# A change to a kernel

A Trainium2 kernel in raw Bass. Each change is traced through the code before it is run; then its result is given, and at the end why.

## The inputs

From the reference program:

~~~python
D_MODEL = 2048
BATCH = 1
SEQ = 256
DEPTH = 1
DEC_BATCH = 1
DEC_SEQ = 64
PAST_LEN = 256
CHUNK = 64
Q_BLOCK = 128
ATT_HEADS = 8
ATT_HD = 64
ATT_WIDTH = ATT_HEADS * 2 * ATT_HD
ROPE_DIM = ATT_HD // 4
ROPE_THETA = 500000.0
SSM_WIDTH = D_MODEL - ATT_WIDTH
SSM_P = 16
SSM_GROUPS = SSM_WIDTH // SSM_P
SSM_N = 64
DT_MIN = 0.001
DT_MAX = 0.1
IN_WIDTH = 3 * ATT_WIDTH + SSM_WIDTH
PEER_HEADS = 8
PEER_KEYS = 128
PEER_EXPERTS = PEER_KEYS * PEER_KEYS
PEER_QDIM = 256
PEER_HALF = PEER_QDIM // 2
PEER_TOPK = 16
PEER_BLOCK = 128
EPS = 1e-6
NEG_INF = -1e30
kernel_name = 'hymba_diffattn_s5_peer_stream_step'
~~~

The reference program's inputs, by name, type and shape:

~~~text
x_prompt: float32 [1, 256, 2048]
x_sample: float32 [1, 64, 2048]
cache_k: float32 [1, 1, 256, 8, 2, 64]
cache_v: float32 [1, 1, 256, 8, 128]
state_ssm_re: float32 [1, 1, 64, 64]
state_ssm_im: float32 [1, 1, 64, 64]
norm1_g: float32 [1, 2048]
w_in: float32 [1, 2048, 4096]
q_norm_g: float32 [1, 64]
k_norm_g: float32 [1, 64]
lambda_q1: float32 [1, 64]
lambda_k1: float32 [1, 64]
lambda_q2: float32 [1, 64]
lambda_k2: float32 [1, 64]
subln_g: float32 [1, 128]
ssm_a_re: float32 [1, 64, 64]
ssm_a_im: float32 [1, 64, 64]
ssm_log_dt: float32 [1, 64]
ssm_b_re: float32 [1, 64, 64, 16]
ssm_b_im: float32 [1, 64, 64, 16]
ssm_c_re: float32 [1, 64, 16, 64]
ssm_c_im: float32 [1, 64, 16, 64]
ssm_d: float32 [1, 1024]
w_glu: float32 [1, 1024, 1024]
b_glu: float32 [1, 1024]
w_out: float32 [1, 2048, 2048]
norm2_g: float32 [1, 2048]
w_peer_q: float32 [1, 2048, 2048]
peer_keys: float32 [1, 8, 2, 128, 128]
peer_u: float32 [1, 16384, 2048]
peer_v: float32 [1, 16384, 2048]
~~~

## The kernel

This version passes the check below. Parts that the changes do not touch are left out, as marked.

~~~python
import math
import numpy as np
import concourse.bass as bass
from concourse import mybir
from contextlib import ExitStack
F32 = mybir.dt.float32
F32R = mybir.dt.float32r
BF16 = mybir.dt.bfloat16
U32 = mybir.dt.uint32
I32 = mybir.dt.int32
ALU = mybir.AluOpType
ACT = mybir.ActivationFunctionType
AX = mybir.AxisListType
P = 128
D = 2048
T_PROMPT, T_SAMPLE = 256, 64
T = T_PROMPT + T_SAMPLE
TILES = [(0, 128), (128, 128), (256, 64)]
NT = len(TILES)
DC = D // P
COLS = 512
# ... lines 22 to 24 left out
SSM_W, SSM_P, GROUPS, SSM_N = 1024, 16, 64, 64
GP = GROUPS // 2
STEP = 8
CH_PROMPT, CH_SAMPLE = T_PROMPT // STEP, T_SAMPLE // STEP
CH = CH_PROMPT + CH_SAMPLE
# ... lines 30 to 35 left out
SLOTS = 4
SECTIONS = 4
SEC = PK // SECTIONS
TOK = T // SEC
LOW = -3.0e38
TWO_PI = (6.28125, 0.0019350051879882812, 3.0199159819e-07)
N_IN, N_GLU, N_OUT, N_PQ = 32, 4, 16, 16
B_IN, B_GLU = 0, N_IN
B_OUT = B_GLU + N_GLU
B_PQ = B_OUT + N_OUT
B_EXP = B_PQ + N_PQ
U_BLK, V_BLK = range(2)
def build(nc, io):
    ctx = ExitStack()
    def sb(name, shape, dt=F32):
        return ctx.enter_context(nc.sbuf_tensor(name, shape, dt))
    def sem(name):
        return ctx.enter_context(nc.semaphore(name))
    with ctx:
# ... lines 55 to 59 left out
            arena = front.enter_context(nc.sbuf_tensor("arena", [P, ARENA], F32))
            small = front.enter_context(nc.sbuf_tensor("small", [P, 960], F32))
        with ExitStack() as front:
            xT = front.enter_context(nc.sbuf_tensor("xT", [P, DC, T], F32))[:, :, :]
        with ExitStack() as front:
            front.enter_context(nc.sbuf_tensor("arena_before_xn2T", [P, 12288], F32))
            xn2T = front.enter_context(nc.sbuf_tensor("xn2T", [P, DC, T], F32))[:, :, :]
            front.enter_context(nc.sbuf_tensor("arena_before_gates", [P, 23184 - 17408], F32))
            gates_T = front.enter_context(nc.sbuf_tensor("gates_T", [P, 2, T], F32))
        experts = sb("experts", [P, 29120])
        x_parts = sb("x_parts", [P, 2, DC, T], F32R)
        w_parts = sb("w_parts", [P, 4, 2, 512], F32R)
        h_parts = sb("h_parts", [P, 2, 2, T], F32R)
        psum = ctx.enter_context(nc.psum_tensor("psum", [P, 8, COLS], F32))
# ... lines 74 to 80 left out
        def at(word, *dims):
            n = math.prod(dims)
            assert word + n <= ARENA, (word, dims)
            r = arena[:, word:word + n]
            if len(dims) == 2:
                return r.rearrange("p (a b) -> p a b", a=dims[0])
            if len(dims) == 3:
                return r.rearrange("p (a b c) -> p a b c", a=dims[0], b=dims[1])
            return r
        def spread(ap, *shape):
            return ap.broadcast_to(list(shape))
        g1, g2 = stat(DC), stat(DC)
# ... lines 93 to 104 left out
        proj = at(5120, 4, NT, 1024)
        sq_full = at(17408, D)
        WX = [at(17408, GP, 128), at(21504, GP, 128)]
# ... lines 108 to 142 left out
        Y = at(17408, STEP * 1024)
        y_tok = at(14336, NT, 1024)
        z_tok = at(17408, NT, 1024)
        bglu = at(20480, 1024)
# ... lines 147 to 168 left out
        GM = ex(10240, SEC * T).rearrange("p (i t) -> p i t", i=SEC)
        acc = ex(20480, DC * T).rearrange("p (a b) -> p a b", a=DC)
        oneB = [ex(25600 + 640 * i, 640, BF16).rearrange("p (a b) -> p a b", a=TOK) for i in range(2)]
        oneA = [ex(26880 + 480 * i, 480, BF16).rearrange("p (a b) -> p a b", a=3) for i in range(2)]
        eqA = ex(27840, 160, BF16).rearrange("p (a b) -> p a b", a=TOK)
        iT, jT = ex(28000, 160, BF16), ex(28160, 160, BF16)
        gpart = ex(28320, 480, BF16).rearrange("p (a b) -> p a b", a=3)
        gsum = ex(28800, TOK * SEC)
        x3 = ex(0, NT * D).rearrange("p (a b) -> p a b", a=NT)
        def a_block(s):
# ... lines 179 to 188 stand in the diff
            yT_tr y_hi y_lo glu_mm glu_b glu_s s_ready mix_tr mix_hi mix_lo x_re out_mm out_x bg
            ssq2 var2 std2 xn2 tr2 xn2T keys x_hi pq_mm qT sc_mm sc_out gmx gex picks pick_tr pickT
            x_lo w_hi w_lo w_used one eq gs_mm gs_out h_g e_w g_lo g_hi e_o e_acc x_sv x_bk fin_tr fin y_out dve act pool rec""".split()
        S = {n: sem(n) for n in names}
        class Chain:
            def __init__(self, eng, name):
# ... lines 195 to 204 left out
        CONSTS = [(ident[:, :], io["ident"]), (g1, io["norm1_g"]), (g2, io["norm2_g"]),
# ... lines 206 to 214 left out
        def _(sp):
            for n, (t0, r) in enumerate(TILES):
                sp.dma_start(x_tok[0:r, n, :], io["x"][t0:t0 + r, :]).then_inc(S[f"x{n}"], 16)
            def turn(source, first, base, i, free=True):
                for s in range(SLOTS):
                    src = io[source][bass.ds(i * SLOTS + (first + s), 1)].rearrange("o p n -> (o p) n")
                    if free:
                        sp.wait_ge(S["w_lo"], i * (4 * SLOTS) + 4 * (base + s - SLOTS + 1))
                    sp.dma_start(ring[:, s, :], src).then_inc(S[f"slot{s}"], 16)
            sp.wait_ge(S["x2"], 16)
            turn("w_in", 0, B_IN, 0, free=False)
# ... lines 226 to 231 stand in the diff
                turn("w_in", 0, B_IN, i)
            turn("w_glu", 0, B_GLU, 0)
            sp.wait_ge(S["qk_ready"], NT)
# ... lines 235 to 240 stand in the diff
            sp.wait_ge(S["qkT"], 12)
            sp.wait_ge(S["u_saved"], 16 * NT)
            sp.dma_start(ckT, io["cache_k"]).then_inc(S["cache"], 16)
            for b in range(2):
                sp.dma_start(cv[:, b, :], io["cache_v"][b * P:(b + 1) * P, :]).then_inc(S["cache"], 16)
            sp.wait_ge(S["pv"], NT * HEADS)
# ... lines 247 to 251 left out
            for half in range(2):
                cc = slice(512 * half, 512 * (half + 1))
                sp.wait_ge(S["y_gl"], 8 * (half + 1))
                sp.dma_start(io["y_tmp"].rearrange("(c i) n -> c i n", i=STEP)[:, :, cc],
                               Y[0:CH, :].rearrange("p (i n) -> p i n", i=STEP)[:, :, cc]).then_inc(S["y_save"], 16)
                sp.wait_ge(S["hc"], 1)
                sp.wait_ge(S["y_save"], 16 * (half + 1))
                for n, (t0, r) in enumerate(TILES):
                    sp.dma_start(y_tok[0:r, n, cc], io["y_tmp"][t0:t0 + r, cc]).then_inc(S[f"y_in{half}"], 16)
            sp.dma_start(bglu, io["b_glu"].partition_broadcast(P)).then_inc(S["bg"], 16)
# ... lines 262 to 266 left out
            with sp.Fori(0, N_OUT // SLOTS) as i:
                turn("w_out", 0, B_OUT, i)
            turn("w_pq", 0, B_PQ, 0)
            sp.wait_ge(S["out_x"], 12)
            for n, (t0, r) in enumerate(TILES):
                sp.dma_start(io["x_tmp"][t0:t0 + r, :], x2[0:r, n, :]).then_inc(S["x_sv"], 16)
            with sp.Fori(1, N_PQ // SLOTS) as i:
                turn("w_pq", 0, B_PQ, i)
# ... lines 275 to 288 left out
        def _(pool):
            pool.wait_ge(S["x2"], 16)
            for dst, src in S5IN:
                pool.dma_start(dst, src).then_inc(S["s5in"], 16)
            def low_parts(first, end):
                with pool.Fori(first // SLOTS, end // SLOTS) as i:
                    for k in range(SLOTS):
                        for q in range(4):
                            pool.wait_ge(S["w_hi"], i * (4 * SLOTS) + (4 * k + q + 1))
                            pool.tensor_tensor(w_parts[:, q, 1, :], ring[:, k, 512 * q:512 * (q + 1)], w_parts[:, q, 0, :].bitcast(F32),
                                               ALU.subtract).then_inc(S["w_lo"], 1)
            low_parts(B_IN, B_IN + N_IN)
            pool.wait_ge(S["in_out"], 8 * NT)
# ... lines 302 to 314 left out
            pool.tensor_tensor(CA[0], CA[0], tmp_ca[0], ALU.subtract).then_inc(S["ca"], 1)
# ... lines 316 to 321 left out
            pool.tensor_tensor(CA[1], tmp_ca[0], tmp_ca[1], ALU.subtract).then_inc(S["ca"], 1)
# ... lines 323 to 337 left out
        def _(act):
            chain = Chain(act, "act")
            for dst, src in CONSTS:
                act.dma_start(dst, src).then_inc(S["consts"], 16)
            for n, (t0, r) in enumerate(TILES):
                act.wait_ge(S[f"x{n}"], 16)
                act.activation(sq_full[0:r, :], x_tok[0:r, n, :], ACT.Square, accum_out=ssq[0:r, n:n + 1]).then_inc(S["ssq"], 1)
                act.wait_ge(S["ssq"], n + 1)
# ... lines 346 to 357 stand in the diff
                for b in range(1, 4):
                    high(0, block + b)
                    if b < 3:
                        high_rows(b + 1, *rows)
            def high(i, b, turn=SLOTS):
                k = b % SLOTS
                act.wait_ge(S[f"slot{k}"], i * (16 * turn // SLOTS) + 16 * (b // SLOTS + 1))
                for q in range(4):
                    if not (isinstance(i, int) and i == b == 0):
# ... lines 367 to 373 stand in the diff
            act.activation(prm[:, 2, :], prm[:, 2, :], ACT.Exp).then_inc(S["s5exp"], 1)
            act.wait_ge(S["s5dt"], 1)
            act.activation(sm_[0], sm_[0], ACT.Exp).then_inc(S["s5exp"], 1)
            act.wait_ge(S["s5dt"], 2)
            act.activation(sm_[1], sm_[1], ACT.Sin).then_inc(S["s5sin"], 1)
            act.activation(sm_[2], sm_[2], ACT.Sin).then_inc(S["s5sin"], 1)
            def evac_in(i, c2):
# ... lines 381 to 387 stand in the diff
                    evac_in(0, 0)
            with act.Fori(1, 3) as i:
                for b in range(8):
                    high(i, b, 8)
                    if b == 0:
                        evac_in(i - 1, 1)
# ... lines 394 to 407 left out
            for n, (t0, r) in enumerate(TILES):
                for j in range(4):
                    act.wait_ge(S["qk_tr"], 4 * n + j + 1)
                    act.activation(qkT[:, 4 * j:4 * j + 4, t0:t0 + r],
                                   bank((4 * n + j) % 8).rearrange("p (a b) -> p a b", a=4)[:, :, 0:r], ACT.Copy).then_inc(S["qkT"], 1)
            keys_of = [128, 256, 320]
            def products_out(parity):
                act.wait_ge(S["k7mm"], parity + 1)
                act.activation(k7.rearrange("p (g c n) -> p c g n", c=2, n=SSM_P)[:, parity],
                               bank(5).rearrange("p (g n) -> p g n", g=GP), ACT.Copy).then_inc(S["k7out"], 1)
            def weights_T(u):
                n, h = divmod(u, HEADS)
# ... lines 420 to 424 left out
                src = bank(4).rearrange("p (a b) -> p a b", a=4)
                act.activation(wT[:, u % 2, 0:full, 0:r], src[:, 0:full, 0:r], ACT.Copy).then_inc(S["wT"], 1)
                if kk % P:
                    act.activation(wT[0:64, u % 2, full, 0:r], src[0:64, full, 0:r], ACT.Copy).then_inc(S["wT_part"], 1)
            for u in range(NT * HEADS):
                n, h = divmod(u, HEADS)
# ... lines 431 to 442 left out
            for k in range(8):
                act.wait_ge(S["ug_tr"], k + 1)
                act.activation(UG[:, 8 * k:8 * k + 8, :], bank(k, 320).rearrange("p (a b) -> p a b", a=8), ACT.Copy).then_inc(S["ug"], 1)
            for q in range(16):
# ... lines 447 to 449 left out
                act.activation(WTs[:, q % 2, :], bank(6 + q % 2), ACT.Copy).then_inc(S["wt"], 1)
# ... lines 451 to 453 left out
                    act.activation(hv[0:r, 0:HEADS], hv[0:r, 0:HEADS], ACT.Sqrt).then_inc(S["ostd"], 1)
            for q in range(16):
                act.wait_ge(S["y_mm"], q + 1)
                dst = Y[0:CH, :].rearrange("p (j g n) -> p g j n", j=STEP, g=GROUPS)
                for g4 in range(4):
                    ins = act.activation(dst[:, 8 * (q // 2) + 2 * g4 + q % 2], psum[0:CH, q % 8, 128 * g4:128 * g4 + 128].rearrange("p (j n) -> p j n", j=STEP),
# ... lines 460 to 468 stand in the diff
            for c in range(2):
                for n, (t0, r) in enumerate(TILES):
# ... lines 471 to 477 stand in the diff
            high(0, B_PQ)
            for n, (t0, r) in enumerate(TILES):
                act.wait_ge(S["out_x"], 9 + n + 1)
                act.activation(xn2[0:r, n, :], x2[0:r, n, :], ACT.Square, accum_out=ssq[0:r, n:n + 1]).then_inc(S["ssq2"], 1)
                act.wait_ge(S["ssq2"], n + 1)
# ... lines 483 to 489 stand in the diff
                    act.activation(qT[:, 4 * c + k, :], bank(4 * (c % 2) + k, T), ACT.Copy).then_inc(S["qT"], 1)
            def scores_out(c):
                for n, (t0, r) in enumerate(TILES):
                    act.wait_ge(S["sc_mm"], NT * c + n + 1)
                    act.activation(sc[0:r, n, COLS * c:COLS * (c + 1)], psum[0:r, 4 * (c % 2) + n, :], ACT.Copy).then_inc(S["sc_out"], 1)
            for b in range(4, N_PQ):
                high(0, B_PQ + b)
# ... lines 497 to 502 left out
            def gelu(s, i, k):
                act.wait_ge(S["w_used"], i * 16 + 4 * (a_block(s) + k + 1))
                act.activation(H[:, bass.ds(i * 4 + k, 1), :].rearrange("p o t -> p (o t)"), bank(k % 2, T),
# ... lines 506 to 508 left out
            for s in range(SECTIONS):
# ... lines 510 to 513 left out
                def gelus(i, first, first_k=0):
                    for k in range(first_k, SLOTS):
                        high(i, a + first + k)
                        gelu(s, i + (-1 if k == 0 else 0), first + (k - 1) % SLOTS)
# ... lines 518 to 546 left out
        def _(dve):
            chain = Chain(dve, "dve")
            def tt(out, a, b, op):
                return dve.tensor_tensor(out, a, b, op)
            def var_of(dst, src, n):
                return dve.tensor_scalar(dst, src, 1.0 / n, EPS, ALU.mult, ALU.add)
            def norm_rows(src, dst, ssq_s, var_s, std_s, xn_s):
                for n, (t0, r) in enumerate(TILES):
                    dve.wait_ge(S[ssq_s], n + 1)
                    var_of(var[0:r, n:n + 1], ssq[0:r, n:n + 1], D).then_inc(S[var_s], 1)
                for n, (t0, r) in enumerate(TILES):
# ... lines 558 to 585 stand in the diff
            chain(tt(nlam, lam2[:, 1:2], lam2[:, 0:1], ALU.subtract))
            chain(dve.tensor_scalar(nlam, nlam, -LAM_INIT, None, ALU.add))
            are, aim, dt = prm[:, 0, :], prm[:, 1, :], prm[:, 2, :]
            mag, half, full = sm_[0], sm_[1], sm_[2]
            ang, cosv, den, nr, cr, ci, ta, tb = sm_[3:11]
            dve.wait_ge(S["s5exp"], 1)
            tt(mag, dt, are, ALU.mult).then_inc(S["s5dt"], 1)
# ... lines 593 to 596 left out
            for part in TWO_PI:
                chain(dve.scalar_tensor_tensor(ang, tb, -part, ang, ALU.mult, ALU.add))
# ... lines 599 to 619 left out
            chain(tt(ci, ci, ta, ALU.subtract))
            chain(tt(ci, ci, den, ALU.mult))
            def times(outr, outi, ar, ai, br, bi, tmp):
                chain(tt(outr, ar, br, ALU.mult))
                chain(tt(tmp, ai, bi, ALU.mult))
                chain(tt(outr, outr, tmp, ALU.subtract))
# ... lines 626 to 633 left out
            for k in range(1, 9):
                chain(dve.tensor_copy(PWR[:, 8 - k, :], AJR[:, k - 1, :]))
                chain(dve.tensor_copy(PWI[:, 8 - k, :], AJI[:, k - 1, :]))
            def per_channel(ap):
                return spread(ap.unsqueeze(2), P, GP, SSM_P)
            def grp(ap):
# ... lines 640 to 645 stand in the diff
            def steps(ap):
                return spread(ap.rearrange("p j g -> p g j").unsqueeze(3), *four)
            def chans(ap):
                return spread(grp(ap).unsqueeze(2), *four)
            qr, qi, br, bi = steps(PWR[:, 1:9, :]), steps(PWI[:, 1:9, :]), chans(bbar[0]), chans(bbar[1])
            for w, x, y, op in ((WX[0], br, bi, ALU.subtract), (WX[1], bi, br, ALU.add)):
# ... lines 652 to 657 stand in the diff
            chain(dve.tensor_copy(a8r[:, 0:32], AJR[:, 7, :]))
            chain(dve.tensor_copy(a8r[:, 32:64], AJR[:, 7, :]))
# ... lines 660 to 666 stand in the diff
                sq = sq_head[0:r, :].rearrange("p (k h d) -> p k h d", k=2, d=HD)
                heads = (r, 2, 16, HD)
                def per_head(ap):
                    return spread(ap[0:r, :].rearrange("p (k h) -> p k h", k=2).unsqueeze(3), *heads)
                chain(tt(sq, v, v, ALU.mult))
                chain(dve.tensor_reduce(hs[0:r, :], sq_head[0:r, :].rearrange("p (g d) -> p g d", d=HD), AX.X, ALU.add))
# ... lines 673 to 678 left out
                a, b = v[:, :, :, 0:8], v[:, :, :, 8:16]
                cosr = spread(rope[0:r, n, 0:8].unsqueeze(1).unsqueeze(1), *half)
                sinr = spread(rope[0:r, n, 8:16].unsqueeze(1).unsqueeze(1), *half)
                m = [rt[0:r, k, :].rearrange("p (k h d) -> p k h d", k=2, d=8) for k in range(4)]
                for k, (e, f) in enumerate(((a, cosr), (b, sinr), (b, cosr), (a, sinr))):
                    chain(tt(m[k], e, f, ALU.mult))
# ... lines 685 to 690 stand in the diff
                r = TILES[n][1]
                dve.wait_ge(S["pv"], u + 1)
                dve.tensor_copy(o_tok[0:r, n, 128 * h:128 * h + 128], psum[0:r, 6 + u % 2, 0:128]).then_inc(S["o_out"], 1)
            dve.wait_ge(S["mask"], 16)
            dve.wait_ge(S["k_out"], 16 * NT)
            units = NT * HEADS
            for u in range(units + 3):
                scores, weights = u < units, 1 <= u <= units
                if scores:
                    n = u // HEADS
                    r, kk, b = TILES[n][1], keys_of[n], u % 2
                    dst, src = sm[u % 3][0:r, :, 0:kk], psum[0:r, 2 * b:2 * b + 2, 0:kk]
# ... lines 703 to 705 left out
                    if n < 2:
                        tt(dst, src, spread(mask[0:r, n:n + 1, 0:kk], r, 2, kk), ALU.add).then_inc(S["s_sm"], 1)
                    else:
                        dve.tensor_copy(dst, src).then_inc(S["s_sm"], 1)
# ... lines 710 to 715 left out
                if scores:
                    dve.wait_ge(S["s_sm"], u + 1)
                    chain.add(dve.tensor_reduce(mx[0:r, b, :], dst, AX.X, ALU.max))
# ... lines 719 to 757 left out
            for ri in range(2):
                for b in range(3):
                    k = min(12, GP - 12 * b)
                    chain(dve.tensor_copy(FS[:, :, 32 * ri + 12 * b:32 * ri + 12 * b + k].rearrange("p c g -> p g c"),
                                          bank(3 * ri + b, 40 * k).rearrange("p (g c) -> p g c", g=k)))
# ... lines 763 to 787 left out
                carried(HP[:, g + 1, 0, :] if g < 3 else HP[:, g, SEG, :], HP[:, g, SEG, :], HP[:, g, 0, :],
                        AR[:, SEG - 1, :], AN[:, SEG - 1, :], t1[:, 0, :], t2[:, 0, :])
            dve.sem_inc(S["hp"], 1)
            inner = (P, 3, SEG - 1, 2 * GP)
            carried(HP[:, 1:4, 1:SEG, :], HP[:, 1:4, 1:SEG, :], spread(HP[:, 1:4, 0:1, :], *inner),
                    spread(AR[:, 0:SEG - 1, :].unsqueeze(1), *inner), spread(AN[:, 0:SEG - 1, :].unsqueeze(1), *inner), far1, far2)
# ... lines 794 to 823 stand in the diff
                chain.wait()
                for k in range(count):
                    chain.add(dve.max_index(index_of(k)[:, 0:8], value_of(k)[:, 0:8], values(k)))
                    chain.add(dve.match_replace(rest_of(k), value_of(k)[:, 0:8], values(k), LOW))
                chain.wait()
                for k in range(count):
# ... lines 830 to 834 left out
            for c in range(4):
                for n, (t0, r) in enumerate(TILES):
                    dve.wait_ge(S["sc_out"], NT * c + n + 1)
                    at_c = slice(HC * n + 4 * c, HC * n + 4 * c + 4)
# ... lines 839 to 841 left out
            for n, (t0, r) in enumerate(TILES):
# ... lines 843 to 849 left out
                tt(gate[0:r, n, :].rearrange("p (h k) -> p h k", h=PH), fv[0:r], spread(fv[0:r, :, 0:1], r, PH, TOPK),
                   ALU.subtract).then_inc(S["gmx"], 1)
# ... lines 852 to 870 left out
            for n, (t0, r) in enumerate(TILES):
                for k, dst in enumerate((gT, iT, jT)):
                    chain(dve.tensor_copy(dst[:, t0:t0 + r], psum[:, 4 + n, 128 * k:128 * k + r]))
            chain(dve.tensor_copy(gpart[:, 0, :], gT))
            chain(tt(grest, gT, gpart[:, 0, :], ALU.subtract))
            chain(dve.tensor_copy(gpart[:, 1, :], grest))
            chain(tt(grest, grest, gpart[:, 1, :], ALU.subtract))
# ... lines 878 to 893 left out
            def gates_out(s, i, k):
                three = psum[:, 2 + 2 * (k % 2):4 + 2 * (k % 2), 0:TOK // 2 * 3 * SEC].rearrange("p b (t c i) -> p b t i c", t=TOK // 2, c=3)
                dst = GM[:, :, bass.ds(i * (4 * TOK) + k * TOK, TOK)].rearrange("p i (b t) -> p b t i", b=2)
                dve.wait_ge(S["gs_mm"], i * 4 + (SEC * s + k + 1))
                dve.tensor_reduce(dst, three, AX.X, ALU.add).then_inc(S["gs_out"], 1)
            def group(s, i, k, first=False):
                one_hots(s, i, k, not (first and s == 0 and k < 2))
                if not (first and k == 0):
                    gates_out(s, i + (-1 if k == 0 else 0), (k - 1) % 4)
            def parts(s, half, i, k, free=True):
                h = H[:, bass.ds(i * 8 + k, 1), :].rearrange("p o t -> p (o t)")
                hi, lo = h_parts[:, k % 2, 0, :], h_parts[:, k % 2, 1, :]
                done = SEC * (2 * s + half) + k + 1
                if half == 0:
                    g = GM[:, bass.ds(i * 8 + k, 1), :].rearrange("p o t -> p (o t)")
                    tt(h, h, g, ALU.mult).then_inc(S["e_w"], 1)
                    dve.wait_ge(S["e_w"], i * 8 + (SEC * s + k + 1))
                if free:
                    dve.wait_ge(S["w_used"], i * 16 + (4 * b_block(s, half) + 2 * (k - 1)))
                dve.tensor_scalar(hi, h, 1.0, None, ALU.mult).then_inc(S["g_hi"], 1)
                dve.wait_ge(S["g_hi"], i * 8 + done)
                tt(lo, h, hi.bitcast(F32), ALU.subtract).then_inc(S["g_lo"], 1)
            for s in range(SECTIONS):
                for k in range(4):
                    group(s, 0, k, first=True)
# ... lines 919 to 924 left out
                for k in range(8):
                    parts(s, 0, 0, k, k >= 2)
                with dve.Fori(1, SEC // 8) as i:
                    for k in range(8):
                        parts(s, 0, i, k)
                for half in range(2):
                    if half == 0:
                        parts(s, 1, 0, 0)
                    for k in range(8):
# ... lines 934 to 938 left out
                        if s == 0:
                            dve.tensor_copy(a, bank(k, T)).then_inc(S["e_acc"], 1)
                        else:
                            tt(a, bank(k, T), a, ALU.add).then_inc(S["e_acc"], 1)
                    if half == 0:
                        for k in range(1, 8):
                            parts(s, 1, 0, k)
                        with dve.Fori(1, SEC // 8) as i:
                            for k in range(8):
                                parts(s, 1, i, k)
            dve.wait_ge(S["x_bk"], 16 * NT)
            for n, (t0, r) in enumerate(TILES):
                for j in range(4):
                    dve.wait_ge(S["fin_tr"], 4 * n + j + 1)
                    xx = x3[0:r, n, COLS * j:COLS * (j + 1)]
                    tt(xx, psum[0:r, (4 * n + j) % 8, :], xx, ALU.add).then_inc(S["fin"], 1)
        @block.tensor
        def _(pe):
            def transposes(src_of, ready, tr, out, quads, extra=0):
                for n, (t0, r) in enumerate(TILES):
                    pe.wait_ge(S[ready], n + 1)
                    for j in range(quads):
# ... lines 961 to 963 left out
                        for k in range(4):
                            ins = pe.transpose(psum[:, m % 8, 128 * k:128 * k + r], src_of(n, r, 4 * j + k), ident[0:r, 0:r])
                        ins.then_inc(S[tr], 1)
            def rows_T(j, src_of, ready, tr, out):
                for n, (t0, r) in enumerate(TILES):
                    m = NT * j + n
                    if ready:
                        pe.wait_ge(S[ready], n + 1)
                    if m >= 4:
                        pe.wait_ge(S[out], m - 3)
                    for k in range(4):
                        ins = pe.transpose(psum[:, 4 + m % 4, 128 * k:128 * k + r], src_of(n, r, 4 * j + k), ident[0:r, 0:r])
                    ins.then_inc(S[tr], 1)
            def rows_ahead(b, lo_s, *rows):
                if b == 0:
                    rows_T(0, *rows)
# ... lines 980 to 986 stand in the diff
                        if ahead and c == q == 0:
                            ahead(dc // 4)
                        pe.wait_ge(S["w_lo"], i * (4 * chunks * per_chunk) + (4 * (g0 + c * per_chunk) + dc + 1))
# ... lines 990 to 1000 stand in the diff
                            ins.then_inc(S["w_used"], 1)
                        else:
                            pe.wait_ge(S[mm], i * (NT * chunks) + NT * (c + 1))
                            pe.sem_inc(S["w_used"], 1)
            pe.wait_ge(S["consts"], ALL_CONSTS)
# ... lines 1006 to 1013 stand in the diff
            def scores(u):
                n, h = divmod(u, HEADS)
                (t0, r), kk = TILES[n], keys_of[n]
                if u >= 2:
                    pe.wait_ge(S["s_sm"], u - 1)
                if u == 2 * HEADS:
                    pe.wait_ge(S["cache"], 48)
                for c in range(2):
                    hp = slice(64 * c, 64 * c + 64)
                    q, out = qkT[hp, h, t0:t0 + r], psum[0:r, 2 * (u % 2) + c, :]
# ... lines 1024 to 1031 left out
            def weights_T(u):
# ... lines 1033 to 1038 left out
                for k, w in enumerate(key_blocks(n)):
                    ins = pe.transpose(psum[0:w, 4, 128 * k:128 * k + r], sm[u % 3][0:r, 0, 128 * k:128 * k + w], ident[0:r, 0:r])
                ins.then_inc(S["w_tr"], 1)
            def values(u):
                (n, h), b = divmod(u, HEADS), u % 2
# ... lines 1044 to 1049 left out
                for k, w in enumerate(blocks):
                    if n < 2:
                        v = proj[0:w, 3, k, 128 * h:128 * h + 128]
                    else:
                        v = cv[0:w, k, 128 * h:128 * h + 128] if k < 2 else proj[0:w, 3, 2, 128 * h:128 * h + 128]
                    ins = pe.matmul(psum[0:r, 6 + b, 0:128], wT[0:w, b, k, 0:r], v, start=k == 0, stop=k == len(blocks) - 1)
                ins.then_inc(S["pv"], 1)
            units = NT * HEADS
            def s5_products(u):
                parity, part = divmod(u, units // 2)
                pr = slice(64 * parity, 64 * parity + 64)
                if u == units // 2:
                    pe.wait_ge(S["k7out"], 1)
                for gp in range(3 * part, min(3 * part + 3, GP)):
                    out = psum[:, 5, 16 * gp:16 * gp + 16]
                    pe.matmul(out, WX[0][pr, gp, :], bcin[pr, 2, 16 * gp:16 * gp + 16], start=True, stop=False)
                    ins = pe.matmul(out, WX[1][pr, gp, :], nci[pr, 16 * gp:16 * gp + 16], start=False, stop=True)
# ... lines 1067 to 1082 left out
            for k in range(8):
                pe.wait_ge(S["xg"], k + 1)
                for j in range(8):
                    ins = pe.transpose(psum[:, k, CH * j:CH * (j + 1)], Xg[0:CH, k % 2, 128 * j:128 * (j + 1)], ident[0:CH, 0:CH])
                ins.then_inc(S["ug_tr"], 1)
            pe.wait_ge(S["ug"], 8)
            def state_matrices(q):
                if q >= 2:
                    pe.wait_ge(S["wt"], q - 1)
                for k in range(4):
                    ins = pe.transpose(psum[:, 6 + q % 2, 128 * k:128 * k + 128], WX[k % 2][:, 2 * q + k // 2, :], ident[:, :])
                ins.then_inc(S["wt_tr"], 1)
            def state_inputs(q):
                pe.wait_ge(S["wt"], q + 1)
                for k in range(8):
                    gp, ri, par = 2 * q + k // 4, (k // 2) % 2, k % 2
                    ins = pe.matmul(psum[64 * par:64 * par + 64, 3 * ri + gp // 12, CH * (gp % 12):CH * (gp % 12) + CH],
# ... lines 1100 to 1110 left out
            def own_inputs(q, k):
                g = 8 * (q // 2) + 2 * k + q % 2
                pe.matmul(psum[0:CH, q % 8, 128 * k:128 * k + 128], UG[:, g, :], Tg[:, :, g, :], start=k == 0, stop=False)
# ... lines 1114 to 1118 left out
            for q in range(16):
                if q >= 8:
                    pe.wait_ge(S["y_gl"], q - 7)
                for k in range(4):
# ... lines 1123 to 1125 left out
                    pr, gp = slice(64 * (g % 2), 64 * (g % 2) + 64), g // 2
                    out = psum[0:CH, q % 8, 128 * k:128 * k + 128]
# ... lines 1128 to 1131 left out
            def y_ahead(b):
                pe.wait_ge(S[f"y_in{b}"], 16 * NT)
                rows_T(b, lambda n, r, dc: y_tok[0:r, n, 128 * dc:128 * (dc + 1)], None, "yT_tr", "y_lo")
                pe.wait_ge(S["y_lo"], NT * (b + 1))
            dense(0, B_GLU, 2, 2, "glu_mm", "glu_b", first=True, ahead=y_ahead)
            pe.wait_ge(S["glu_b"], 6)
            pe.wait_ge(S["o_ready"], NT)
            dense(0, B_OUT, 4, 4, "out_mm", "out_x", first=True, ahead=lambda b: rows_ahead(
                b, "mix_lo", lambda n, r, dc: (o_tok if dc < 8 else z_tok)[0:r, n, 128 * (dc % 8):128 * (dc % 8) + 128],
                "s_ready" if b else "o_ready", "mix_tr", "mix_lo"))
            pe.wait_ge(S["out_x"], 12)
            def product(out, q, column, moving, start, stop):
                c = slice(column, column + 128)
                pe.matmul(out, w_parts[:, q, 0, c], moving(0), start=start, stop=False)
                pe.matmul(out, w_parts[:, q, 0, c], moving(1), start=False, stop=False)
                return pe.matmul(out, w_parts[:, q, 1, c], moving(0), start=False, stop=stop)
            def key_scores(c):
                pe.wait_ge(S["qT"], 4 * (c + 1))
                for n, (t0, r) in enumerate(TILES):
                    for j in range(4):
                        hc = 4 * c + j
                        ins = pe.matmul(psum[0:r, 4 * (c % 2) + n, 128 * j:128 * j + 128], qT[:, hc, t0:t0 + r],
# ... lines 1154 to 1156 left out
            for c in range(4):
                for b in range(4):
                    if c == 0:
                        rows_ahead(b, "x_lo", lambda n, r, dc: xn2[0:r, n, 128 * dc:128 * (dc + 1)], "xn2", "tr2", "xn2T")
                    if c and b == 1:
                        key_scores(c - 1)
                    for q in range(4):
                        pe.wait_ge(S["w_lo"], 4 * B_PQ + 16 * c + 4 * b + q + 1)
                        for k in range(4):
                            if c >= 2 and b == q == k == 0:
                                pe.wait_ge(S["sc_out"], NT * (c - 1))
                            ins = product(psum[:, 4 * (c % 2) + k, 0:T], q, 128 * k, lambda p: x_parts[:, p, 4 * b + q, :],
# ... lines 1169 to 1171 left out
            def spread_gates(i, step, g, free=True):
# ... lines 1173 to 1175 left out
                for t in range(TOK):
                    b, n = divmod(t, TOK // 2)
                    ins = pe.matmul(psum[:, 2 + 2 * (g % 2) + b, 3 * SEC * n:3 * SEC * (n + 1)], oneB[g % 2][:, t, :],
                                    oneA[g % 2][:, :, SEC * t:SEC * (t + 1)], start=True, stop=True)
                ins.then_inc(S["gs_mm"], 1)
            for s in range(SECTIONS):
                def block_in(i, b, free=True):
                    if free:
                        pe.wait_ge(S["h_g"], i * 4 + (SEC * s + b - 1))
                    for q in range(4):
                        pe.wait_ge(S["w_lo"], i * 16 + (4 * (a_block(s) + b) + q + 1))
                        for d in range(4):
                            dc = 4 * q + d
                            ins = product(bank(b % 2, T), q, 128 * d, lambda p: x_parts[:, p, dc, :], dc == 0, dc == DC - 1)
                        ins.then_inc(S["w_used"], 1)
                if s == 0:
# ... lines 1192 to 1198 left out
                    for n, (t0, r) in enumerate(TILES):
                        pe.wait_ge(S["picks"], n + 1)
                        for k, src in enumerate((gate, pick_i, pick_j)):
                            ins = pe.transpose(psum[:, 4 + n, 128 * k:128 * k + r], src[0:r, n, :], ident[0:r, 0:r])
# ... lines 1203 to 1219 left out
                for half in range(2):
                    def experts_out(i, first=False, last=False):
                        for k in range(SLOTS):
                            for q in range(4):
# ... lines 1224 to 1227 left out
                                start, stop = first and k == ii == 0, last and k == 3 and ii == 1
                                for d in range(4):
# ... lines 1230 to 1232 left out
                                    ins = product(bank(dd, T), q, 128 * d, lambda p: h_parts[:, ii, p, :], start, stop)
# ... lines 1234 to 1236 left out
                    experts_out(0, first=True)
# ... lines 1238 to 1240 left out
            for n, (t0, r) in enumerate(TILES):
                for j in range(4):
# ... lines 1243 to 1247 left out
                    for k in range(4):
                        ins = pe.transpose(psum[0:r, m % 8, 128 * k:128 * k + 128], acc[:, 4 * j + k, t0:t0 + r], ident[:, :])
                    ins.then_inc(S["fin_tr"], 1)
def stream(w, order=None):
    rows, columns = w.shape
    b = w.reshape(rows // COLS, 4, P, columns // COLS, COLS).transpose(3, 0, 2, 1, 4)
    if order is not None:
# ... lines 1255 to 1259 left out
def kernel(**inputs):
# ... lines 1261 to 1268 left out
    for n, (t0, r) in enumerate(TILES):
# ... lines 1270 to 1278 left out
    u = a["peer_u"][0].reshape(PK, P, DC, P)
    v = a["peer_v"][0].reshape(SECTIONS, SEC // 2, 2, P, 2, 1024)
    arrays = {
        "x": x, "ident": np.eye(P, dtype=np.float32), "iota": np.arange(P, dtype=np.float32), "rope": rope.reshape(P, -1),
        "mask": mask, "dmask": dmask, "skip": skip,
        "norm1_g": a["norm1_g"][0].reshape(DC, P).T, "norm2_g": a["norm2_g"][0].reshape(DC, P).T,
# ... lines 1285 to 1302 left out
    io = {k: nc.dram_tensor(f"in_{k}", v.shape, F32, kind="ExternalInput").ap() for k, v in arrays.items()}
    outs = {"y": (T, D), "k_all": (T, 1024), "v_all": (T, 1024), "states": (P, 2, 2 * GP)}
    for k, shape in outs.items():
        io[k] = nc.dram_tensor(f"out_{k}", shape, F32, kind="ExternalOutput").ap()
    for k, n in (("u_tmp", 1024), ("y_tmp", 1024), ("x_tmp", D)):
        io[k] = nc.dram_tensor(k, (T, n), F32, kind="Internal").ap()
# ... lines 1309 to 1312 left out
    kp, ks = (k[s].reshape(1, 1, -1, HEADS, 2, HD) for s in (slice(0, T_PROMPT), slice(T_PROMPT, T)))
    vp, vs = (v[s].reshape(1, 1, -1, HEADS, 2 * HD) for s in (slice(0, T_PROMPT), slice(T_PROMPT, T)))
    return (y[None, :T_PROMPT], y[None, T_PROMPT:], kp, vp, st[0, 0], st[0, 1], ks, vs, st[1, 0], st[1, 1])
~~~

## The check

Each version is built for the chip and then run in the instruction-level simulator with its race detector on. The run must end, and the outputs must be finite and agree with the reference within bounds. A version can fail by a data race, a semaphore race, a deadlock, NaN or inf, wrong values, a read of memory that it has not written, or a refusal by the build. The simulator fills memory that was never written with NaN and refuses most reads of bytes that still belong to an earlier tile. The race detector takes semaphore waits and drains, with what follows from them, as order. Queue order serves between TensorE's matmuls and transposes, except in the row-tile case below; on another engine it does not order a compute instruction's write after an earlier compute instruction's read, whatever the distance. It also counts as data races, when nothing orders them, two engines on one PSUM bank and 32-partition quadrant, reads included; two matmuls from different row tiles of one tiling mode into one bank and quadrant; and two Pool instructions in which different Q7 cores both read or both write the same 16 partitions, the cores being counted from each operand's start partition. A wait on an engine's compute instruction covers its earlier compute instructions. Most reads of SBUF or PSUM bytes last written under another tensor's name are refused, padding included.

## Change 1, to the kernel above

~~~diff
--- before.py
+++ after.py
@@ -179,10 +179,19 @@
             return B_EXP + 2 * SEC * s
         def b_block(s, half):
             return a_block(s) + SEC + half * SEC // 2
+        xd = x_parts[:, :, :, :].rearrange("p a d t -> p (a d t)").rearrange("p (d c) -> p d c", d=DC)
+        LOW_AT = (384, 512, 320)
+        def dense_part(p, j, n):
+            t0 = LOW_AT[n] if p else TILES[n][0]
+            return xd[:, 4 * j:4 * j + 4, t0:t0 + TILES[n][1]]
+        def peer_part(p, j, n):
+            t0, r = TILES[n]
+            return x_parts[:, p, 4 * j:4 * j + 4, t0:t0 + r]
+        fold = at(25600, COLS)
         def bank(b, n=COLS):
             return psum[:, b, 0:n]
         names = """consts x0 x1 x2 ssq var std rst xn tr1 xT x1_hi x1_lo mask ca dk
-            slot0 slot1 slot2 slot3 in_mm in_out u_saved s5in
+            slot0 slot1 slot2 slot3 in_mm in_out in_fold u_saved s5in
             lam_e lam s5dt s5exp s5sin s5w k7mm k7out k7st tz v_out k_out
             hvar hstd qk_ready qk_tr qkT  xg cache s_mm s_sm s_mx s_exp w_ready w_tr wT wT_part pv o_out
             ovar ostd o_ready x_in xs ug_tr ug wt_tr wt f_mm f_out hp hc h_out y_mm y_gl y_save y_in0 y_in1
@@ -226,6 +235,7 @@
             with sp.Fori(1, N_IN // SLOTS // 2) as i:
                 turn("w_in", 0, B_IN, i)
             sp.wait_ge(S["in_out"], 2 * NT)
+            sp.wait_ge(S["in_fold"], 2)
             for n, (t0, r) in enumerate(TILES):
                 sp.dma_start(io["u_tmp"][t0:t0 + r, :], proj[0:r, 0, n, :]).then_inc(S["u_saved"], 16)
             with sp.Fori(N_IN // SLOTS // 2, N_IN // SLOTS) as i:
@@ -235,6 +245,7 @@
             for n, (t0, r) in enumerate(TILES):
                 sp.dma_start(io["k_all"][t0:t0 + r, :], proj[0:r, 2, n, :]).then_inc(S["k_out"], 16)
             sp.wait_ge(S["in_out"], 8 * NT)
+            sp.wait_ge(S["in_fold"], 8)
             for n, (t0, r) in enumerate(TILES):
                 sp.dma_start(io["v_all"][t0:t0 + r, :], proj[0:r, 3, n, :]).then_inc(S["v_out"], 16)
             sp.wait_ge(S["k_out"], 16 * NT)
@@ -346,12 +357,12 @@
             for n, (t0, r) in enumerate(TILES):
                 act.wait_ge(S["var"], n + 1)
                 act.activation(var[0:r, n:n + 1], var[0:r, n:n + 1], ACT.Sqrt).then_inc(S["std"], 1)
-            def high_rows(j, ready, hi_s, src=None):
+            def high_rows(j, part, ready, hi_s, src=None):
                 for n, (t0, r) in enumerate(TILES):
                     m = NT * j + n
                     act.wait_ge(S[ready], m + 1)
                     rows = bank(4 + m % 4).rearrange("p (a b) -> p a b", a=4)[:, :, 0:r] if src is None else src[:, 4 * j:4 * j + 4, t0:t0 + r]
-                    act.activation(x_parts[:, 0, 4 * j:4 * j + 4, t0:t0 + r], rows, ACT.Copy).then_inc(S[hi_s], 1)
+                    act.activation(part(0, j, n), rows, ACT.Copy).then_inc(S[hi_s], 1)
             def start_product(block, *rows):
                 high_rows(0, *rows)
                 high_rows(1, *rows)
@@ -367,7 +378,7 @@
                         act.wait_ge(S["w_used"], i * (4 * turn) + (4 * b + q - 3))
                     act.activation(w_parts[:, q, 0, :], ring[:, k, 512 * q:512 * (q + 1)], ACT.Copy).then_inc(S["w_hi"], 1)
             high(0, B_IN)
-            start_product(B_IN, "xT", "x1_hi", xT)
+            start_product(B_IN, dense_part, "xT", "x1_hi", xT)
             act.wait_ge(S["lam_e"], 1)
             act.activation(lam2, lam2, ACT.Exp).then_inc(S["lam"], 1)
             act.wait_ge(S["s5in"], 16 * len(S5IN))
@@ -381,7 +392,7 @@
                 for n, (t0, r) in enumerate(TILES):
                     dst = proj[0:r, bass.ds(i, 1), n, c2 * COLS:(c2 + 1) * COLS].rearrange("p o n -> p (o n)")
                     act.wait_ge(S["in_mm"], i * (2 * NT) + (c2 * NT + n + 1))
-                    act.activation(dst, psum[0:r, 3 * c2 + n, :], ACT.Copy).then_inc(S["in_out"], 1)
+                    act.activation(dst, psum[0:r, 3 * c2 + n, :] if n < 2 else psum[64:128, 3 * c2 + n, :], ACT.Copy).then_inc(S["in_out"], 1)
             for b in range(4, 8):
                 high(0, b)
                 if b == 4:
@@ -460,9 +471,9 @@
                                          ACT.Gelu_apprx_tanh)
                 ins.then_inc(S["y_gl"], 1)
             high(0, B_GLU)
-            high_rows(0, "yT_tr", "y_hi")
+            high_rows(0, dense_part, "yT_tr", "y_hi")
             high(0, B_GLU + 1)
-            high_rows(1, "yT_tr", "y_hi")
+            high_rows(1, dense_part, "yT_tr", "y_hi")
             for b in range(2, N_GLU):
                 high(0, B_GLU + b)
             high(0, B_OUT)
@@ -471,7 +482,7 @@
                     act.wait_ge(S["glu_b"], 3 * c + n + 1)
                     zz = z_tok[0:r, n, c * COLS:(c + 1) * COLS]
                     act.activation(zz, zz, ACT.Sigmoid).then_inc(S["glu_s"], 1)
-            start_product(B_OUT, "mix_tr", "mix_hi")
+            start_product(B_OUT, dense_part, "mix_tr", "mix_hi")
             with act.Fori(1, N_OUT // SLOTS) as i:
                 for b in range(SLOTS):
                     high(i, B_OUT + b)
@@ -483,7 +494,7 @@
             for n, (t0, r) in enumerate(TILES):
                 act.wait_ge(S["var2"], n + 1)
                 act.activation(var[0:r, n:n + 1], var[0:r, n:n + 1], ACT.Sqrt).then_inc(S["std2"], 1)
-            start_product(B_PQ, "xn2T", "x_hi", xn2T)
+            start_product(B_PQ, peer_part, "xn2T", "x_hi", xn2T)
             def queries_out(c):
                 act.wait_ge(S["w_used"], 4 * B_PQ + 16 * (c + 1))
                 for k in range(4):
@@ -558,28 +569,32 @@
                     dve.wait_ge(S[std_s], n + 1)
                     chain(dve.reciprocal(rstd[0:r, n:n + 1], var[0:r, n:n + 1]))
                     dve.tensor_scalar(dst[0:r, n, :], src[0:r, n, :], rstd[0:r, n:n + 1], None, ALU.mult).then_inc(S[xn_s], 1)
+            def folded(b):
+                chain(dve.tensor_copy(fold[0:64, :], psum[64:128, b, :]))
+                chain(tt(fold[0:64, :], psum[0:64, b, :], fold[0:64, :], ALU.add))
+                return fold[0:64, :]
             def gain_out(j, dst, gain, tr_s, out_s):
                 for n, (t0, r) in enumerate(TILES):
                     m = NT * j + n
                     dve.wait_ge(S[tr_s], m + 1)
                     tt(dst[:, 4 * j:4 * j + 4, t0:t0 + r], bank(4 + m % 4).rearrange("p (a b) -> p a b", a=4)[:, :, 0:r],
                        spread(gain[:, 4 * j:4 * j + 4].unsqueeze(2), P, 4, r), ALU.mult).then_inc(S[out_s], 1)
-            def low_rows(j, hi_s, lo_s, src=None):
+            def low_rows(j, parts, hi_s, lo_s, src=None):
                 for n, (t0, r) in enumerate(TILES):
                     m = NT * j + n
-                    part = (slice(None), slice(4 * j, 4 * j + 4), slice(t0, t0 + r))
-                    rows = bank(4 + m % 4).rearrange("p (a b) -> p a b", a=4)[:, :, 0:r] if src is None else src[part]
+                    rows = (bank(4 + m % 4).rearrange("p (a b) -> p a b", a=4)[:, :, 0:r] if src is None
+                            else src[:, 4 * j:4 * j + 4, t0:t0 + r])
                     dve.wait_ge(S[hi_s], m + 1)
-                    tt(x_parts[:, 1][part], rows, x_parts[:, 0][part].bitcast(F32), ALU.subtract).then_inc(S[lo_s], 1)
-            def rows_out(dst, gain, tr_s, out_s, hi_s, lo_s):
+                    tt(parts(1, j, n), rows, parts(0, j, n).bitcast(F32), ALU.subtract).then_inc(S[lo_s], 1)
+            def rows_out(dst, gain, tr_s, out_s, parts, hi_s, lo_s):
                 for j in range(5):
                     if j < 4:
                         gain_out(j, dst, gain, tr_s, out_s)
                     if j:
-                        low_rows(j - 1, hi_s, lo_s, dst)
+                        low_rows(j - 1, parts, hi_s, lo_s, dst)
             norm_rows(x_tok, x_tok, "ssq", "var", "std", "xn")
             dve.wait_ge(S["consts"], ALL_CONSTS)
-            rows_out(xT, g1, "tr1", "xT", "x1_hi", "x1_lo")
+            rows_out(xT, g1, "tr1", "xT", dense_part, "x1_hi", "x1_lo")
             chain(tt(lam_in[:, 0:2, :], lam_in[:, 0:2, :], lam_in[:, 2:4, :], ALU.mult))
             dve.tensor_reduce(lam2, lam_in[:, 0:2, :], AX.X, ALU.add).then_inc(S["lam_e"], 1)
             dve.wait_ge(S["lam"], 1)
@@ -640,6 +655,11 @@
                 return ap.rearrange("p (g n) -> p g n", g=GP)
             times(grp(bbar[0]), grp(bbar[1]), per_channel(cr), per_channel(ci), grp(bcin[:, 0, :]), grp(bcin[:, 1, :]),
                   grp(tmp_big.rearrange("p a b -> p (a b)")[:, 0:512]))
+            def fold_in(c):
+                kind, c2 = divmod(c, 2)
+                dst = proj[0:64, kind, 2, c2 * COLS:(c2 + 1) * COLS]
+                dve.wait_ge(S["in_out"], NT * (c + 1))
+                tt(dst, psum[0:64, 3 * c2 + 2, :], dst, ALU.add).then_inc(S["in_fold"], 1)
             four = (P, GP, STEP, SSM_P)
             def cols(ap):
                 return ap.rearrange("p g (j n) -> p g j n", j=STEP)
@@ -652,6 +672,8 @@
                 chain(tt(cols(w), qr, x, ALU.mult))
                 chain(tt(cols(tmp_big), qi, y, ALU.mult))
                 chain(tt(w, w, tmp_big, op))
+                if w is WX[0]:
+                    fold_in(0)
             chain(dve.tensor_scalar(nci, bcin[:, 3, :], -1.0, None, ALU.mult))
             a8 = lam_in.rearrange("p a b -> p (a b)")
             a8r, a8n = a8[:, 0:64], a8[:, 64:128]
@@ -660,7 +682,9 @@
             chain(dve.tensor_scalar(a8n[:, 0:32], AJI[:, 7, :], -1.0, None, ALU.mult))
             chain(dve.tensor_copy(a8n[:, 32:64], AJI[:, 7, :]))
             dve.sem_inc(S["s5w"], 1)
-            dve.wait_ge(S["in_out"], 6 * NT)
+            for c in range(1, 6):
+                fold_in(c)
+            dve.wait_ge(S["in_fold"], 6)
             dve.wait_ge(S["u_saved"], 16 * NT)
             for n, (t0, r) in enumerate(TILES):
                 v = proj[0:r, 1:3, n, :].rearrange("p k (h d) -> p k h d", d=HD)
@@ -685,6 +709,8 @@
                 chain(tt(a, m[0], m[1], ALU.subtract))
                 chain(tt(b, m[2], m[3], ALU.add))
                 dve.sem_inc(S["qk_ready"], 1)
+            fold_in(6)
+            fold_in(7)
             keys_of = [128, 256, 320]
             def head_out(u):
                 n, h = divmod(u, HEADS)
@@ -794,30 +820,34 @@
             dve.tensor_copy(HCt.rearrange("p x (s c) -> p x s c", s=SEGS),
                             HP[:, :, 0:SEG, :].rearrange("p s c x -> p x s c")).then_inc(S["hc"], 1)
             for j in range(2):
-                low_rows(j, "y_hi", "y_lo")
+                low_rows(j, dense_part, "y_hi", "y_lo")
             dve.wait_ge(S["bg"], 16)
             for c in range(2):
                 for n, (t0, r) in enumerate(TILES):
                     dve.wait_ge(S["glu_mm"], 3 * c + n + 1)
                     cc = slice(c * COLS, (c + 1) * COLS)
-                    tt(z_tok[0:r, n, cc], psum[0:r, 3 * c + n, :], bglu[0:r, cc], ALU.add).then_inc(S["glu_b"], 1)
+                    out = psum[0:r, 3 * c + n, :] if n < 2 else folded(3 * c + n)
+                    tt(z_tok[0:r, n, cc], out, bglu[0:r, cc], ALU.add).then_inc(S["glu_b"], 1)
+            dve.wait_ge(S["glu_b"], 2 * NT)
             for j in range(2):
-                low_rows(j, "mix_hi", "mix_lo")
+                low_rows(j, dense_part, "mix_hi", "mix_lo")
             for half in range(2):
                 dve.wait_ge(S[f"y_in{half}"], 16 * NT)
             dve.wait_ge(S["glu_s"], 2 * NT)
             for n, (t0, r) in enumerate(TILES):
                 tt(z_tok[0:r, n, :], z_tok[0:r, n, :], y_tok[0:r, n, :], ALU.mult).then_inc(S["s_ready"], 1)
             for j in (2, 3):
-                low_rows(j, "mix_hi", "mix_lo")
+                low_rows(j, dense_part, "mix_hi", "mix_lo")
             dve.wait_ge(S["x_re"], 16 * NT)
             for c in range(4):
                 for n, (t0, r) in enumerate(TILES):
                     dve.wait_ge(S["out_mm"], 3 * c + n + 1)
                     xx = x2[0:r, n, c * COLS:(c + 1) * COLS]
-                    tt(xx, psum[0:r, 3 * (c % 2) + n, :], xx, ALU.add).then_inc(S["out_x"], 1)
+                    out = psum[0:r, 3 * (c % 2) + n, :] if n < 2 else folded(3 * (c % 2) + n)
+                    tt(xx, out, xx, ALU.add).then_inc(S["out_x"], 1)
+                dve.wait_ge(S["out_x"], NT * (c + 1))
             norm_rows(x2, xn2, "ssq2", "var2", "std2", "xn2")
-            rows_out(xn2T, g2, "tr2", "xn2T", "x_hi", "x_lo")
+            rows_out(xn2T, g2, "tr2", "xn2T", peer_part, "x_hi", "x_lo")
             def top16(rows, values, value_of, index_of, rest_of, count):
                 for k in range(count):
                     chain.add(dve.max(value_of(k)[:, 0:8], values(k)))
@@ -980,7 +1010,7 @@
                 if b < 3:
                     rows_T(b + 1, *rows)
                 pe.wait_ge(S[lo_s], NT * (b + 1))
-            def dense(i, g0, per_chunk, chunks, mm, out, first=False, ahead=None):
+            def dense(i, g0, per_chunk, chunks, mm, out, first=False, ahead=None, fold_s=None):
                 for c in range(chunks):
                     for dc in range(4 * per_chunk):
                         q = dc % 4
@@ -990,11 +1020,19 @@
                         for n, (t0, r) in enumerate(TILES):
                             if dc == 0 and not (first and c < 2):
                                 pe.wait_ge(S[out], i * (NT * chunks) + (NT * (c - 2) + n + 1))
+                                if fold_s and n == 2:
+                                    pe.wait_ge(S[fold_s], i * chunks + (c - 1))
                             start, stop = dc == 0, dc == 4 * per_chunk - 1
-                            o, xh, xl = psum[0:r, 3 * (c % 2) + n, :], x_parts[:, 0, dc, t0:t0 + r], x_parts[:, 1, dc, t0:t0 + r]
-                            pe.matmul(o, xh, w_parts[:, q, 0, :], start=start, stop=False)
-                            pe.matmul(o, xh, w_parts[:, q, 1, :], start=False, stop=False)
-                            ins = pe.matmul(o, xl, w_parts[:, q, 0, :], start=False, stop=stop)
+                            b = 3 * (c % 2) + n
+                            if n < 2:
+                                o, xh, xl = psum[:, b, :], xd[:, dc, t0:t0 + r], xd[:, dc, LOW_AT[n]:LOW_AT[n] + r]
+                                pe.matmul(o, xh, w_parts[:, q, 0, :], start=start, stop=False)
+                                pe.matmul(o, xh, w_parts[:, q, 1, :], start=False, stop=False)
+                                ins = pe.matmul(o, xl, w_parts[:, q, 0, :], start=False, stop=stop)
+                            else:
+                                both = xd[:, dc, t0:t0 + 2 * r]
+                                pe.matmul(psum[:, b, :], both, w_parts[:, q, 0, :], start=start, stop=False)
+                                ins = pe.matmul(psum[:, b, :], both, w_parts[:, q, 1, :], start=False, stop=stop)
                             if stop:
                                 ins.then_inc(S[mm], 1)
                         if not stop:
@@ -1006,8 +1044,9 @@
             dense(0, B_IN, 4, 2, "in_mm", "in_out", first=True, ahead=lambda b: rows_ahead(
                 b, "x1_lo", lambda n, r, dc: x_tok[0:r, n, 128 * dc:128 * (dc + 1)], "xn", "tr1", "xT"))
             with pe.Fori(1, 4) as i:
-                dense(i, B_IN, 4, 2, "in_mm", "in_out")
+                dense(i, B_IN, 4, 2, "in_mm", "in_out", fold_s="in_fold")
             pe.wait_ge(S["in_out"], 8 * NT)
+            pe.wait_ge(S["in_fold"], 8)
             transposes(lambda n, r, hh: proj[0:r, 1 + hh // 8, n, 128 * (hh % 8):128 * (hh % 8) + 128], "qk_ready", "qk_tr", "qkT", 4)
             pe.wait_ge(S["qkT"], 12)
             keys_of = [128, 256, 320]
~~~

### Trace

1. Hunks in order.
   - `xd`, `LOW_AT`, `dense_part`, `peer_part`: `x_parts` seen as 16 × 640 columns. `fold` is arena words 25600 to 26111. A semaphore `in_fold` is added.
   - SP waits on `in_fold` 2 before `u_tmp`, and 8 before `v_all`.
   - `high_rows`, `low_rows`, `rows_out` and `start_product` take a part function.
   - `evac_in` reads PSUM partitions 64:128 for tile 2.
   - `folded(b)` on VectorE sums the halves of a bank through `fold`.
   - `fold_in(c)` adds PSUM 0:64 into `proj` tile 2. Calls: 0 inside the WX loop, 1 to 5 before the q/k work, 6 and 7 after it.
   - The GLU and out loops use `folded`. A `glu_b` wait is added after the GLU loop, an `out_x` wait inside the out loop.
   - `dense` uses one 128-column stationary operand for tile 2, with `fold_s` waits. TensorE waits on `in_fold` 8 before the q/k transposes.

2. Do the column ranges of `xd` collide? High parts take 0:128, 128:256 and 256:320. Low parts take 384:512, 512:640 and 320:384. These are disjoint and end at 640 = 2·320. `both = xd[:, dc, t0:t0 + 2 * r]` is 256:384, so high rows land on PSUM 0:63 and low rows on 64:127. The two matmuls give hi·wh + hi·wl and lo·wh + lo·wl; the halves sum to the product, with the small lo·wl term extra. All 128 columns are written by ACT and VectorE before `lo_s` releases TensorE. The values hold.

3. Does `x_parts` change layout safely from phase to phase? For B_OUT, ACT writes after `mix_tr`, whose transposes TensorE issues behind the GLU matmuls, and matmuls complete in program order as the Trainium skill (TensorE page) states. For B_PQ, TensorE waits `out_x` 12, which needs every out matmul, before the `tr2` transposes; `xn2T` then follows on VectorE, so its earlier low writes are covered too. Closed.

4. Can the `in_fold` waits deadlock or let a bank be overwritten? Chunk index 2i+c reuses the bank of chunk 2i+c−2.
   - i=1, c=0 waits `in_fold` 2+0−1 = 1, thus `fold_in(0)`.
   - i=2, c=1 waits 4, thus `fold_in(3)`, whose index is 5−2 = 3.
   - i=3, c=1 waits 6, thus `fold_in(5)`.
   All match. `fold_in(0)` needs `in_out` 3, from ACT after its S5 activations, which earlier VectorE work feeds. SP's stop at `in_fold` 2 comes after blocks up to 15 are queued, and chunks 0 and 1 use only blocks 0 to 7. `fold_in(6)` follows `qk_ready`; TensorE needs only 6 folds to finish chunk 7, and SP waits for 8 folds after the `qk_ready` wait. No cycle appears.

5. Is `fold_in` ordered against ACT and SP? `dve.wait_ge(S["in_out"], NT * (c + 1))` follows ACT's third evacuation of that chunk, so the read of `dst` sees ACT's copy and ACT has left the bank. The same tile of `proj` is read by SP only after `in_fold` 2 or 8, or, for `k_all`, after `qk_ready`, and by VectorE's q/k code after `dve.wait_ge(S["in_fold"], 6)`. Closed by those waits. PSUM 0:64 and `proj[0:64]` as operands involve one PSUM input only, which the PSUM page allows VectorE.

6. Is `folded` ordered inside itself? The copy writes `fold`, and `chain(...)` takes the emitted instruction; its body is left out, but its use throughout on dependent pairs reads as increment then wait. The add then rewrites `fold` in place, again chained. The consuming add therefore sees the finished sum.

7. Is `fold` free again when the next call writes it? In the GLU loop, c=0, n=2:
   `out = psum[0:r, 3 * c + n, :] if n < 2 else folded(3 * c + n)`
   `tt(z_tok[0:r, n, cc], out, bglu[0:r, cc], ALU.add).then_inc(S["glu_b"], 1)`
   This add reads `fold` and raises `glu_b` to 3. Then c=1: wait `glu_mm` 4, add; wait 5, add; wait 6, then `folded(5)`, whose first instruction `dve.tensor_copy(fold[0:64, :], psum[64:128, b, :])` writes the same 64 partitions × 512 words. A chain wait follows that copy and cannot precede it. The only VectorE waits in between are `glu_mm` 4, 5 and 6.

8. Does any `glu_mm` value imply `glu_b` 3 through another engine? `dense(0, B_GLU, 2, 2, ..., first=True, ...)` skips its `out` wait when `first and c < 2`, and `chunks` is 2, so it never waits on `glu_b`. Its other waits are `w_lo` and its own `mm`, plus `y_ahead`, which waits `y_in` and `y_lo` during c=0. `w_lo` comes from Pool behind ACT's `high` calls. ACT issues all four GLU blocks and `high(0, B_OUT)` before its sigmoid loop first waits on `glu_b`. SP's weight turns wait on `w_lo`. Nothing on the path to `glu_mm` 6 passes through `glu_b` 3.

9. Does VectorE order do it instead? The check says a queue other than TensorE's does not order a compute instruction's write after an earlier compute instruction's read, whatever the distance, so the two adds of c=1 between them do not help. The new `dve.wait_ge(S["glu_b"], 2 * NT)` stands at the level of `for c in range(2)`, after both passes: it separates the GLU's last read from the out phase, not c=0 from c=1.

10. Does the out loop share this? There `dve.wait_ge(S["out_x"], NT * (c + 1))` is inside the c loop, so each `folded` write follows the previous reading add, for c=1, 2 and 3. That phase is ordered.

11. Are the banks free of conflicts? GLU tile 2 uses banks 2 and 5. TensorE waits `glu_b` 6 before the mix transposes in banks 4 to 7, and `glu_b` is raised after the folded reads. In the out phase TensorE waits on `out_x` per tile for c≥2. Whether a left-out array lies on words 25600 to 26111 cannot be settled from the printed lines; `WX[1]` and `Y` both end at 25600.

12. Weighing: layout, fold counts and bank reuse hold. One pair is unordered on every schedule: the GLU's c=0 read of `fold` and the c=1 copy into it, both on VectorE with no covering wait. The forecast is that the race detector stops there; values would otherwise look right.

Verdict before the run: it fails with a data race (chance of passing: 5 in 100).

### Result

The version failed with a data race.

~~~text
RaceCondition: Single-core race (core 0)
WRITE(arena) without proper synchronization with prior op READ(arena) which is DVE instruction #487, but this WRITE is only synchronized with DVE instructions through #486.
Prior Instruction I-4397 : DVE TensorTensor wait:S[dve]>=283 out=[dt.float32@arena_set+19456:[[43590, 64], [1, 512]]] in=[dt.float32@arena_set+25600:[[43590, 64], [1, 512]], dt.float32@arena_set+20480:[[43590, 64], [1, 512]]] op=AluOpType.add  update:S[glu_b]++1
Current Instruction I-4403 : DVE TensorCopy wait:S[glu_mm]>=6 out=[dt.float32@arena_set+25600:[[43590, 64], [1, 512]]] in=[dt.float32@psum_set+264704:[[4096, 64], [1, 512]]]  update:S[dve]++1
~~~

## Trying a fix

Steps 7 to 9 found this fault: #487 (I-4397) is the GLU add reading `fold` at arena+25600 for `c` 0, and I-4403 is `folded(5)`'s copy. The repair must put a `glu_b` wait between passes; moving the existing wait inside, as the out loop does, suffices.

~~~diff
--- before.py
+++ after.py
@@ -829,5 +829,5 @@
                     out = psum[0:r, 3 * c + n, :] if n < 2 else folded(3 * c + n)
                     tt(z_tok[0:r, n, cc], out, bglu[0:r, cc], ALU.add).then_inc(S["glu_b"], 1)
-            dve.wait_ge(S["glu_b"], 2 * NT)
+                dve.wait_ge(S["glu_b"], NT * (c + 1))
             for j in range(2):
                 low_rows(j, dense_part, "mix_hi", "mix_lo")
~~~

The first pass now ends with a wait for `glu_b` 3, which the add reading `fold` raises, so `folded(5)` copies after that read; the second pass ends at 6, as before. VectorE makes all these increments itself in earlier instructions, so no deadlock comes of it. The risk is a fault in the out or expert phase that the stop hid, such as a left-out array on words 25600 to 26111; the printed waits there hold, so passing is likely. Chance of passing: 88 in 100.

The patched version passed the check.

The run confirms that the moved wait orders the read before the copy; on a chip the patched version was not run. It cures the fault. It also holds the first two adds of c=1, which do not touch `fold`, behind the c=0 read; the same wait for 3 just before `folded(5)` would order only what the fault needs. "The repair must put a `glu_b` wait between passes" is too strong: a chained last add, with `glu_b` still raised after it, or a second scratch would also serve.

## Why change 1 failed

The rule is the check's: outside TensorE, queue order does not order a compute instruction's write after an earlier compute instruction's read, whatever the distance. Before the change the GLU loop had no scratch: each add read its own PSUM bank and `bglu` and wrote its own slice of `z_tok`, so no trip rewrote what an earlier one had read.

On a chip, not run: the Trainium skill's VectorE page describes a DRAIN before the next op, and its PSUM page calls the queue strict FIFO, with two c=1 adds between. Yet the VectorE page warns that the DRAIN is no visibility fence for a read after a write. Whether this write after a read does harm on a chip is left open here.

The trace in hindsight. The forecast before the run of change 1 was right. Steps 7 to 9 decided it, and they hold.

Step 6 rested on the left-out body of `Chain`. Step 11's doubt about an overlap was left open by the failure; the patched version keeps `fold` at the same words and passes, so the check found no conflict there. The out loop, which step 10 called ordered, passed unchanged.

To carry over. When a change adds one scratch buffer that a loop rewrites on an engine other than TensorE, look for a wait or a drain that covers the scratch's last reader before the next trip writes it. The wait may be on that reader's own semaphore or on anything ordered after the reader.
